# A change to a kernel

A Trainium2 kernel in raw Bass. Each change is traced through the code before it is run; then its result is given, and at the end why.

## The inputs

From the reference program:

~~~python
D_MODEL = 2048
BATCH = 1
SEQ = 512
DEPTH = 1
DEC_BATCH = 8
DEC_SEQ = 8
PAST_LEN = 2048
PAGE_SIZE = 128
N_HEADS = 8
QK_NOPE_DIM = 128
QK_ROPE_DIM = 64
V_HEAD_DIM = 128
Q_RANK = 512
KV_RANK = 256
MLA_WIDTH = N_HEADS * V_HEAD_DIM
MLA_SCALE = (QK_NOPE_DIM + QK_ROPE_DIM) ** -0.5
ROPE_THETA = 10000.0
Q_BLOCK = 128
POOL_GROUPS = 4
POOL_WINDOWS = (2, 4, 8, 16)
POOL_GROUP_DIM = 128
POOL_WIDTH = POOL_GROUPS * POOL_GROUP_DIM
POOL_STATE_LEN = 15
MEM_TOKENS = 256
MEM_HEADS = 4
MEM_HEAD_DIM = 128
MEM_WIDTH = MEM_HEADS * MEM_HEAD_DIM
D_MIX = MLA_WIDTH + POOL_WIDTH + MEM_WIDTH
D_IN = Q_RANK + KV_RANK + QK_ROPE_DIM + POOL_WIDTH + MEM_WIDTH + D_MIX
SPLIT_POINTS = (Q_RANK, Q_RANK + KV_RANK, Q_RANK + KV_RANK + QK_ROPE_DIM,
                Q_RANK + KV_RANK + QK_ROPE_DIM + POOL_WIDTH,
                Q_RANK + KV_RANK + QK_ROPE_DIM + POOL_WIDTH + MEM_WIDTH)
RMS_EPS = 1e-6
kernel_name = "hymba_mla_pool_memory_decode_step"
~~~

The reference program's inputs, by name, type and shape:

~~~text
x_prompt: float32 [1, 512, 2048]
x_sample: float32 [8, 8, 2048]
mem_prompt: float32 [1, 256, 2048]
cache_ckv: float32 [1, 160, 128, 256]
cache_krope: float32 [1, 160, 128, 64]
page_table: int32 [8, 16]
state_pool: float32 [1, 8, 15, 512]
cache_mem_k: float32 [1, 8, 256, 4, 128]
cache_mem_v: float32 [1, 8, 256, 4, 128]
attn_norm: float32 [1, 2048]
mem_norm: float32 [1, 2048]
w_in: float32 [1, 2048, 3904]
q_a_norm: float32 [1, 512]
w_q_b: float32 [1, 512, 8, 192]
kv_a_norm: float32 [1, 256]
w_k_b: float32 [1, 256, 8, 128]
w_v_b: float32 [1, 256, 8, 128]
w_pool: float32 [1, 4, 128, 128]
pool_scale: float32 [1, 512]
w_mem_kv: float32 [1, 2048, 1024]
w_out: float32 [1, 2048, 2048]
final_norm: float32 [2048]
~~~

## The kernel

This version passes the check below. Parts that the changes do not touch are left out, as marked.

~~~python
import math
from contextlib import ExitStack
import numpy as np
import concourse.bass as bass
from concourse import mybir
F32 = mybir.dt.float32
F32R = mybir.dt.float32r
I32 = mybir.dt.int32
ALU = mybir.AluOpType
ACT = mybir.ActivationFunctionType
AX = mybir.AxisListType.X
P = 128
D = 2048
SEQ = 512
DB, DS = 8, 8
NS = DB * DS
T = SEQ + NS
TH = T // 2
TT = 5
KD = D // P
PAST, PAGE = 2048, 128
NPAGE = PAST // PAGE
NH, NOPE, ROPE, DV = 8, 128, 64, 128
QR, KVR = 512, 256
KV = KVR + ROPE
SCALE = (NOPE + ROPE) ** -0.5
GR, GW, STATE = 4, (2, 4, 8, 16), 15
# ... lines 28 to 30 left out
EPS = 1e-6
MEM_UNITS = KD
KV_UNITS, KV_K = 6, 3
UU, QA, PGATE, GATE, QM = range(0, 4), (4, 5, 6, 11), range(7, 11), range(12, 24), range(24, 28)
FEATS, FRONT = 28, 12
# ... lines 36 to 42 stand in the diff
ULEN = UPAD + SEQ + DB * (STATE + DS)
UEXT = STATE + DS
def f32(ap):
    return ap.bitcast(F32)
def product(pe, out, a, b, start, stop):
    pe.matmul(out, a[0], b[0], start=start, stop=False)
    pe.matmul(out, a[0], b[1], start=False, stop=False)
# ... lines 50 to 55 stand in the diff
    with nc.sbuf_tensor(f"{name}_below", [P, max(below, 4) // 4], F32):
        if below:
            with nc.sbuf_tensor(name, shape, dtype) as one:
                return one
    with nc.sbuf_tensor(name, shape, dtype) as one:
# ... lines 61 to 63 left out
        self.nc, self.at = nc, start
# ... lines 65 to 71 left out
    def sem(self, name):
        one = self.held.enter_context(self.nc.semaphore(name))
        self.used.append(one)
        return one
# ... lines 76 to 83 left out
def rsqrt(dve, link, v, root, t, out):
    link(dve.reciprocal(out, root))
    link(dve.tensor_tensor(t, out, out, ALU.mult))
    link(dve.tensor_tensor(t, t, v, ALU.mult))
    link(dve.tensor_scalar(t, t, -0.5, 1.5, ALU.mult, ALU.add))
    link(dve.tensor_tensor(out, out, t, ALU.mult))
def load_units(sp, a, s, u0, u1):
    for u in range(u0, u1):
# ... lines 92 to 123 stand in the diff
        sem = s.sem
        xraw, xhi, xlo, gx = s.xraw, s.xhi, s.xlo, s.gx
        at = Map(nc, 0)
        memkv, xnat = at("memkv", [P, 2, 2 * MW]), at("x_nat", [P, 2, D])
        gmem, rm = at("g_mem", [P, KD]), at("rm", [P, 16])
# ... lines 129 to 152 stand in the diff
        kv_z, kv_sq, kv_n, rope, prep = sem("p_kvz"), sem("p_kvsq"), sem("p_kvn"), sem("p_rope"), sem("p_prep")
# ... lines 154 to 168 stand in the diff
                def x_chunk(c):
                    k0, k1 = X_CHUNKS[c]
# ... lines 171 to 186 stand in the diff
                for dst, src in ((psc[:], a["pool_scale_c"]),
                                 (icnt[:], a["inv_count"]), (cos[:], a["cos_t"]), (sin[:], a["sin_t"]),
# ... lines 189 to 205 stand in the diff
                        (a["o_ckv_p"].rearrange("(i p) c -> p i c", p=P), s.kvn[:, 0:4, 0:KVR]),
                        (a["o_kr_p"].rearrange("(i p) c -> p i c", p=P), s.kvn[:, 0:4, KVR:KV]),
# ... lines 208 to 214 stand in the diff
                    sp.dma_start(a["o_pool_s"][b, STATE - DS:STATE, :],
                                 xnat[DS * b:DS * b + DS, 1, 0:GR * P]).then_inc(out, 16)
                for g in range(GR):
                    load_units(sp, a, s, BASE + 18 + 2 * g, BASE + 20 + 2 * g)
                    sp.wait_ge(gated, 2 * g + 2)
# ... lines 220 to 223 left out
            def _(pool):
                pool.memset(s.ident[:], 0.0).then_inc(ident, 1)
                pool.memset(s.ones[:], 1.0).then_inc(ident, 1)
                pool.memset(rx[:], 1.0).then_inc(prep, 1)
                pool.memset(s.kvn[:, 4, :], 0.0).then_inc(prep, 1)
                pool.wait_ge(ident, 2)
                pool.affine_select(out=s.ident[:], in_=s.ident[:], compare_op=ALU.not_equal, fill=1.0,
                                   base=0, pattern=[[-1, P]], channel_multiplier=1).then_inc(ident, 1)
                pool.wait_ge(kv_z, TT)
# ... lines 233 to 240 left out
                pool.tensor_tensor(k1, t[0], t[1], ALU.subtract).then_inc(rope, 1)
                pool.tensor_tensor(k2, t[2], t[3], ALU.add).then_inc(rope, 1)
                pool.wait_ge(st_in, 16)
                pool.memset(U[:, :, 0:UPAD], 0.0).then_inc(prep, 1)
                for g in range(GR):
                    src = s0[:, DB * STATE * g:DB * STATE * (g + 1)].rearrange("p (b t) -> p b t", t=STATE)
                    pool.tensor_copy(by_seq(U[:, g, :])[:, :, 0:STATE], src).then_inc(prep, 1)
                n = 0
                for g in range(GR):
                    pool.wait_ge(u_ready, 4 * (g + 1))
                    if g == 0:
                        pool.wait_ge(prep, 3 + GR)
# ... lines 253 to 255 left out
                    lo = 0
                    for level in range(g + 1):
                        sh = 1 << level
                        lo += sh
                        pool.tensor_tensor(nxt[:, lo:ULEN], cur[:, lo:ULEN], cur[:, lo - sh:ULEN - sh],
                                           ALU.add).then_inc(win, 1)
# ... lines 262 to 264 left out
                for g, j in enumerate(PGATE):
# ... lines 266 to 270 left out
                    pool.tensor_tensor(v, po[:, g, :], th[:], ALU.mult).then_inc(gated, 1)
                pool.wait_ge(gated, 2 * GR)
            @block.scalar
            def _(act):
                def row_source(r):
                    return a["x"][P * r:P * r + rows(r), :] if r < TT else a["mem"][P * (r - TT):P * (r - TT) + P, :]
                def row_count(r):
                    return rows(r) if r < TT else P
                def load_row(r):
                    act.dma_start(xnat[0:row_count(r), r % 2, :], row_source(r)).then_inc(xn[r % 2], 16)
                def square_row(r):
                    m = row_count(r)
                    act.wait_ge(xn[r % 2], 16 * (r // 2 + 1))
                    e = xnat[0:m, r % 2, :]
                    total = rx[0:m, 0, r:r + 1] if r < TT else rm[0:m, r - TT:r - TT + 1]
                    act.activation(e, e, ACT.Square, accum_out=total).then_inc(sq, 1)
# ... lines 287 to 335 stand in the diff
                    if j == 7:
                        act.wait_ge(tail, 1)
                        act.activation(xnat[0:STATE, 0, 0:GR * P], k4[0:STATE, 2, :], ACT.Copy).then_inc(tail_sb, 1)
                        act.activation(xnat[0:NS, 1, 0:GR * P], k4[0:NS, 3, :], ACT.Copy).then_inc(tail_sb, 1)
                    if j in PGATE:
                        g = j - PGATE[0]
# ... lines 342 to 344 left out
                        act.activation(th[:], gt[:, g % GT, :], ACT.Sigmoid).then_inc(bent, 1)
                act.wait_ge(bent, GR)
            @block.vector
            def _(dve):
                n = [0]
                def link(ins):
                    n[0] += 1
                    ins.then_inc(chain, 1)
                    dve.wait_ge(chain, n[0])
                l = [0]
                def m_link(ins):
# ... lines 356 to 419 stand in the diff
                    u = BASE + 2 * j + 2
                    split_lo(dve, s, u, u + 2)
                    dve.wait_ge(s.w_used, u)
                    acc = zacc(j)
# ... lines 424 to 439 stand in the diff
                            dve.wait_ge(s.spilled[q % GT], 16 * (q // GT))
# ... lines 441 to 447 stand in the diff
                        dve.wait_ge(win, (g + 1) * (g + 2) // 2)
                        sm = (s0, s1)[g % 2]
                        if g:
                            dve.wait_ge(pooled, g)
                        dve.scalar_tensor_tensor(out=wide[:, 0:SEQ], in0=sm[:, UPAD:UPAD + SEQ], scalar=1.0 / GW[g],
                                                 in1=U[:, g, UPAD:UPAD + SEQ], op0=ALU.mult, op1=ALU.subtract).then_inc(chain, 1)
                        n[0] += 1
                        link(dve.scalar_tensor_tensor(out=wide[:, SEQ:T].rearrange("p (b t) -> p b t", t=DS),
                                                      in0=by_seq(sm)[:, :, STATE:UEXT], scalar=1.0 / GW[g],
                                                      in1=by_seq(U[:, g, :])[:, :, STATE:UEXT], op0=ALU.mult, op1=ALU.subtract))
                        link(dve.tensor_tensor(wide[:, 0:UPAD], sm[:, UPAD:2 * UPAD], icnt[:, g, :], ALU.mult))
                        link(dve.tensor_tensor(wide[:, 0:UPAD], wide[:, 0:UPAD], U[:, g, UPAD:2 * UPAD], ALU.subtract))
                        link(dve.tensor_copy(dhi[:], wide[:, 0:T]))
# ... lines 461 to 478 stand in the diff
                    for i in range(2):
                        x = (mhi[:, k, P * i:P * i + P], mlo[:, k, P * i:P * i + P])
                        if k == 0 and i == 1:
                            pe.wait_ge(kv_raw, 1)
# ... lines 483 to 515 stand in the diff
                        for g in range(GR):
                            pe.transpose(k4[0:STATE, 2, P * g:P * g + P], U[:, g, UPAD + SEQ - STATE:UPAD + SEQ], s.ident[:])
# ... lines 518 to 529 stand in the diff
                        last.then_inc(pooled, 1)
def z_evacs(j):
    return j - min(j, GR)
def evacuated(pe, z_out, u_ready, j):
    if j in UU:
        pe.wait_ge(u_ready, 4 * (j + 1))
# ... lines 536 to 548 left out
FIRST = BASE + 2 * FRONT
# ... lines 550 to 553 left out
def middle_stage(nc, a, s):
    with ExitStack() as ctx:
        sem = s.sem
        xhi, xlo, rbc, gt, th = s.xhi, s.xlo, s.rbc, s.gt, s.th
        at = Map(nc, 0)
# ... lines 559 to 579 left out
        at = Map(nc, kr_raw + 2 * 4 * 4 * KW)
        sq, v, root, r = at("zq_sq", [P, 4, T]), at("qv", [P, T]), at("qroot", [P, T]), at("qr", [P, T])
        rt = place(nc, kr_raw + 2 * 4 * 4 * KW, "rope_tmp", [NS, 4, NH * 32])
        at = Map(nc, v_raw)
        wqn, wqr, wkt = at("wqn", [P, 4, NH * NOPE]), at("wqr", [P, 4, NH * ROPE]), at("wkt", [P, NH, KVR])
        qn, qrt = at("qn_s", [P, NH * NS]), at("qr_tok", [NS, NH, 2 * ROPE])
        at = Map(nc, kr_raw)
# ... lines 587 to 590 left out
        at = Map(nc, kr_raw)
        s.wqr_lo = at("wqr_lo", [P, 4, NH * ROPE], F32R)
        at.at = kr_raw + 8 * NH * ROPE * 4
# ... lines 594 to 598 left out
        squared, summed, chain, rooted, normed = sem("q_sq"), sem("q_sum"), sem("q_chain"), sem("q_root"), sem("q_norm")
# ... lines 600 to 603 left out
        half, z_out, bent, gated = sem("f_half"), sem("f_zout"), sem("f_bent"), sem("f_gated")
# ... lines 605 to 612 left out
        def by_seq(ap, par):
            return ap.rearrange("p (h b t) -> p b h t", h=NH, b=DB)[:, par::2, :, :]
        def hl(ap, part, par):
            lo = NS * (part ^ par)
            return ap[:, par::2, lo:lo + NS].rearrange("p b (h t) -> p b h t", h=NH)
        def mine(b, part):
            lo = NS * ((b % 2) ^ part)
# ... lines 620 to 626 left out
        with nc.Block() as block:
            @block.sync
            def _(sp):
                page = {}
                def load_keys(n):
                    if n >= KRING:
                        sp.wait_ge(sc_ps, n - KRING + 1)
                    for j in range(4):
                        page[n, j] = sp.value_load(pages[0:1, 4 * n + j:4 * n + j + 1], min_val=0, max_val=a["cache"].shape[0] - 1)
                        sp.dma_start(kraw[:, n % KRING, j, :],
                                     a["cache"][bass.ds(page[n, j], 1), :, KVR:PW].rearrange("o p c -> (o p) c")).then_inc(k_in[n % KRING], 16)
                def load_values(m):
                    if m >= VRING:
                        sp.wait_ge(pv, m - VRING + 1)
                    for j in range(4):
                        sp.dma_start(vraw[:, m % VRING, j, :],
                                     a["cache"][bass.ds(page.pop((m, j)), 1), :, 0:KVR].rearrange("o p c -> (o p) c")).then_inc(v_in[m % VRING], 16)
                def store_gate(j):
                    if j in GATE:
                        q = j - GATE[0]
                        sp.wait_ge(gated, q + 1)
                        sp.dma_start(s.spill[GATE_TILE[q + GR]], gt[:, gate_slot(j), :]).then_inc(s.spilled[gate_slot(j)], 16)
# ... lines 649 to 655 left out
                for dst, src in ((gq, a["q_a_norm_c"]), (cs, a["cos_t"][0:NS, 4, :]), (sn, a["sin_t"][0:NS, 4, :])):
                    sp.dma_start(dst[:], src).then_inc(tab, 16)
# ... lines 658 to 780 left out
            def _(dve):
# ... lines 782 to 791 left out
                def fill(p0, p1):
                    for p in range(p0, p1):
# ... lines 794 to 799 left out
                        if p % 4 >= 2:
# ... lines 801 to 804 left out
                            acc = z[:, (2 * j + hf) % 3, 0:TH]
# ... lines 806 to 869 left out
                for n_ in range(STEPS):
# ... lines 871 to 873 left out
                    if n_ < QUADS:
# ... lines 875 to 878 left out
                        dve.tensor_tensor_reduce(out=sc[at, 512 * q:512 * q + 512], in0=p_s[at, n_ % 2, :],
                                                 in1=low[at, :], scale=1.0, scalar=-3.0e38, op0=ALU.add, op1=ALU.max,
                                                 accum_out=mx[at, q:q + 1]).then_inc(sc_sb, 1)
# ... lines 882 to 885 left out
                    if q == 0 and b < DB:
                        dve.wait_ge(tail_low, b + 1)
                        tlink(dve.tensor_tensor(ttmp[at, :], p_m[at, 0:NS], ttmp[at, :], ALU.add))
                        dve.tensor_tensor_reduce(out=sc[at, PAST:KEYS], in0=ttmp[at, :], in1=msk[at, NS - DS - DS * b:2 * NS - DS - DS * b],
                                                 scale=1.0, scalar=-3.0e38, op0=ALU.add, op1=ALU.max,
                                                 accum_out=mx[at, 4:5]).then_inc(tail_sb, 1)
# ... lines 892 to 1081 left out
def attention_stage(nc, a, s):
    with ExitStack() as ctx:
        sem = s.sem
        W = HEAD_W
        wr, wl = s.wqk, s.wqk_lo
        at = Map(nc, 0)
# ... lines 1088 to 1100 left out
        at = Map(nc, s.early[1])
# ... lines 1102 to 1106 left out
        at = Map(nc, operands)
        qmh, qml = at("qm_hi", [P, MH, SEQ], F32R), s.qm_lo
        kmh, kml = at("km_hi", [P, MH, MT], F32R), at("km_lo", [P, MH, MT], F32R)
        at = Map(nc, s.early[0])
# ... lines 1111 to 1113 left out
        at = Map(nc, 0)
# ... lines 1115 to 1125 left out
        w_hi, w_lo, qk_ps, qk_hi, qk_lo = sem("a_whi"), sem("a_wlo"), sem("a_qkps"), sem("a_qkhi"), sem("a_qklo")
# ... lines 1127 to 1168 left out
        with nc.Block() as block:
            @block.sync
            def _(sp):
                def load_units(u0, u1):
                    for u in range(u0, u1):
                        g, v = divmod(u, 8)
                        b = 4 * g + v % 4
                        src = a["mem_kt"][b] if v < 4 else a["mem_v"][b]
                        if g:
                            sp.wait_ge(u_used, v + 1)
                        sp.dma_start(unit(u), src).then_inc(u_in[v], 16)
# ... lines 1180 to 1211 left out
            def _(act):
                def latents(k):
                    act.activation(qah[:, k, :], s.zq[:, k, 0:SEQ], ACT.Copy).then_inc(qa_hi, 1)
# ... lines 1215 to 1218 left out
                def rope_high(i):
                    rows = slice(P * i, P * i + P)
# ... lines 1221 to 1234 left out
                def exps(h, i):
                    act.wait_ge(nmax, 4 * h + i + 1)
                    act.activation(p_rows(h, i), p_rows(h, i), ACT.Exp, bias=st[:, h % 2, 0, i:i + 1], scale=-1.0,
                                   accum_out=st[:, h % 2, 1, i:i + 1]).then_inc(exped, 1)
# ... lines 1239 to 1256 left out
                def m_exps(n):
# ... lines 1258 to 1262 left out
                    for i in range(4):
                        act.activation(m_probs(n)[:, i, :], m_scores(i), ACT.Exp, bias=mst[:, n % 2, 1, i:i + 1], scale=MSCALE,
                                       accum_out=mst[:, n % 2, 2, i:i + 1]).then_inc(m_exp, 1)
# ... lines 1266 to 1372 left out
                def latents(k):
                    dve.wait_ge(qa_hi, k + 1)
                    dve.tensor_tensor(qal[:, k, 0:SEQ], s.zq[:, k, 0:SEQ], f32(qah[:, k, :]), ALU.subtract).then_inc(qa_lo, 1)
# ... lines 1376 to 1818 left out
        sem = s.sem
# ... lines 1820 to 1826 left out
        acc = ctx.enter_context(nc.psum_tensor("y_acc", [P, 8, 512], F32))
        landed = [sem(f"y_in{i}") for i in range(ORAW)]
        x_in, g_in, m_hi, m_lo, w_hi, w_lo, used = sem("y_x"), sem("y_g"), sem("y_mhi"), sem("y_mlo"), sem("y_whi"), sem("y_wlo"), sem("y_used")
        lowd, added, squared, chain, root, scaled, out = sem("y_low"), sem("y_added"), sem("y_sq"), sem("y_chain"), sem("y_root"), sem("y_scaled"), s.stored[2]
# ... lines 1831 to 1841 left out
        def rows(i):
            return P if i < TT - 1 else NS
# ... lines 1844 to 1995 left out
        sem = s.sem
        always = lambda n: ctx.enter_context(nc.semaphore(n))
        s.stored = [always(f"stored_{n}") for n in ("memory", "latents", "outputs")]
        s.w_landed = [always(f"w_landed{i}") for i in range(RAW)]
        s.w_hi, s.w_lo, s.w_used = always("w_hi_done"), always("w_lo_done"), always("w_used")
# ... lines 2001 to 2003 left out
        s.ident, s.ones = sb("ident", [P, P]), sb("ones", [P, P])
        s.xraw, s.xlo = place(nc, 0, "x_raw", [P, KD, T]), place(nc, 0, "x_lo", [P, KD, T], F32R)
# ... lines 2006 to 2062 left out
    w_kv = np.zeros((KV_UNITS * KV_K * P, KV), np.float32)
    w_kv[:D] = w[:, QR:QR + KV]
    w_kv = w_kv.reshape(KV_UNITS, KV_K, P, KV).transpose(0, 2, 1, 3).reshape(KV_UNITS, P, KV_K * KV)
# ... lines 2066 to 2073 left out
    w_feat = np.stack(feats).reshape(FEATS, 2, 8, P, P).transpose(0, 1, 3, 2, 4).reshape(2 * FEATS, P, 8 * P)
# ... lines 2075 to 2109 left out
~~~

## The check

Each version is built for the chip and then run in the instruction-level simulator with its race detector on. The run must end, and the outputs must be finite and agree with the reference within bounds. A version can fail by a data race, a semaphore race, a deadlock, NaN or inf, wrong values, a read of memory that it has not written, or a refusal by the build. The simulator fills memory that was never written with NaN and refuses most reads of bytes that still belong to an earlier tile.

## Change 1, to the kernel above

~~~diff
--- before.py
+++ after.py
@@ -36,7 +36,8 @@
 BASE = KV_UNITS + MEM_UNITS
 UNITS = BASE + 2 * FEATS
 SLOT = 1024
-RAW, SPL = 4, 2
+RAW, SPL, HI = 4, 2, 3
+MIXED = MEM_UNITS // 2
 GATE_TILE = list(range(8, 12)) + list(range(0, 8)) + list(range(12, 16))
 GT = 3
 UPAD = 16
@@ -50,6 +51,10 @@
     return pe.matmul(out, a[1], b[0], start=False, stop=stop)
 def kv_rows(c):
     return range(KV_K * c, min(KV_K * c + KV_K, KD))
+def mem_unit(k):
+    return KV_UNITS + 3 * (k // 2) + k % 2
+def feat_unit(p):
+    return KV_UNITS + 3 * p + 2 if p < MIXED else BASE + p
 def unit_width(u):
     return KV * len(kv_rows(u)) if u < KV_UNITS else SLOT
 def place(nc, below, name, shape, dtype=F32):
@@ -92,32 +97,41 @@
         if u >= RAW:
             sp.wait_ge(s.w_used, u - RAW + 1)
         dst = s.wraw[:, u % RAW, 0:unit_width(u)]
+        i, r = divmod(u - KV_UNITS, 3)
         if u < KV_UNITS:
             src = a["w_kv"][u][:, 0:unit_width(u)]
-        elif u < BASE:
-            src = a["w_mem_kv"][P * (u - KV_UNITS):P * (u - KV_UNITS) + P, :]
+        elif i >= MIXED:
+            src = a["w_feat"][u - BASE]
+        elif r == 2:
+            src = a["w_feat"][i]
         else:
-            src = a["w_feat"][u - BASE]
+            src = a["w_mem_kv"][P * (2 * i + r):P * (2 * i + r) + P, :]
         sp.dma_start(dst, src).then_inc(s.w_landed[u % RAW], 16)
-def split_hi(act, s, u0, u1):
+def hi_slot(s, u):
+    n = (u + HI - 1) % HI if u < FIRST else u % SPL
+    return s.whi[:, n, :] if n < SPL else s.whx[:]
+def hi_free(eng, s, u):
+    before = u - (HI if u < FIRST + SPL else SPL)
+    if before >= 0:
+        eng.wait_ge(s.w_used, before + 1)
+def split_hi(act, s, u0, u1, lo=0):
     for u in range(u0, u1):
         act.wait_ge(s.w_landed[u % RAW], 16 * (u // RAW + 1))
-        if u >= SPL:
-            act.wait_ge(s.w_used, u - SPL + 1)
+        hi_free(act, s, u)
         w = unit_width(u)
-        act.activation(s.whi[:, u % SPL, 0:w], s.wraw[:, u % RAW, 0:w], ACT.Copy).then_inc(s.w_hi, 1)
-def split_lo(dve, s, u0, u1):
+        act.activation(hi_slot(s, u)[:, lo:w], s.wraw[:, u % RAW, lo:w], ACT.Copy).then_inc(s.w_hi, 1)
+def split_lo(dve, s, u0, u1, lo=0):
     for u in range(u0, u1):
         dve.wait_ge(s.w_hi, u + 1)
         w = unit_width(u)
-        dve.tensor_tensor(s.wlo[:, u % RAW, 0:w], s.wraw[:, u % RAW, 0:w], f32(s.whi[:, u % SPL, 0:w]),
+        dve.tensor_tensor(s.wlo[:, u % RAW, lo:w], s.wraw[:, u % RAW, lo:w], f32(hi_slot(s, u)[:, lo:w]),
                           ALU.subtract).then_inc(s.w_lo, 1)
 def wait_split(pe, s, u):
     pe.wait_ge(s.w_hi, u + 1)
     pe.wait_ge(s.w_lo, u + 1)
 def split_pair(s, u):
-    return s.whi[:, u % SPL, :], s.wlo[:, u % RAW, :]
-X_CHUNKS = ((0, 2), (2, 4), (4, 8), (8, 12), (12, 16))
+    return hi_slot(s, u), s.wlo[:, u % RAW, :]
+X_CHUNKS = ((0, 1), (1, 2), (2, 4), (4, 8), (8, 12), (12, 16))
 ROWS = TT + 2
 def front_stage(nc, a, s):
     with ExitStack() as ctx:
@@ -129,24 +143,28 @@
         wpr, wph, wpl = at("w_pool_raw", [P, GR, P]), at("w_pool_hi", [P, GR, P], F32R), at("w_pool_lo", [P, GR, P], F32R)
         gkv, cos, sin = at("g_kv", [P, KVR]), at("cos", [P, TT, 32]), at("sin", [P, TT, 32])
         icnt, psc, rx = at("inv_count", [P, GR, UPAD]), at("pool_scale", [P, GR]), at("rx", [P, 8, TT])
+        s.whx = at("w_hi_more", [P, SLOT], F32R)
+        U = at("u_ext", [P, GR, ULEN])
         mem = at.at
         mraw, mhi = at("mem_raw", [P, KD, MT]), at("mem_hi", [P, KD, MT], F32R)
         mlo = place(nc, mem, "mem_lo", [P, KD, MT], F32R)
         at = Map(nc, mem)
         dhi, dlo = at("diff_hi", [P, T], F32R), at("diff_lo", [P, T], F32R)
         po = at("pool_out", [P, GR, T])
+        xs = s.zq_lo[:].rearrange("p k t -> p (k t)")[:, 0:KD * 2 * NS].rearrange("p (k t) -> p k t", k=KD)
+        wins = s.qm[:].rearrange("p h t -> p (h t)")
+        s0, s1 = wins[:, 0:ULEN], wins[:, ULEN:2 * ULEN]
+        us = wins[:, 2 * ULEN:2 * ULEN + GR * NS].rearrange("p (g t) -> p g t", g=GR)
         rbc, gt, th = s.rbc, s.gt, s.th
         wide = gt[:].rearrange("p a t -> p (a t)")
         z = ctx.enter_context(nc.psum_tensor("z_acc", [P, 2, 2, 512], F32))
         k4 = ctx.enter_context(nc.psum_tensor("kv_acc", [P, 4, 512], F32))
-        U, us = at("u_ext", [P, GR, ULEN]), at("u_new", [P, GR, NS])
-        s0, s1 = at("win_0", [P, ULEN])[:], at("win_1", [P, ULEN])[:]
         def by_seq(ap):
             return ap[:, UPAD + SEQ:ULEN].rearrange("p (b t) -> p b t", t=UEXT)
         def halves(ap):
             return ap.rearrange("p (a b) -> p a b", a=2)
         xt_landed, memx = [sem(f"p_xt{i}") for i in range(len(X_CHUNKS))], [sem(f"p_memx{i}") for i in range(4)]
-        x_hi, m_hi, m_lo, gx_in, kv_raw = sem("p_xhi"), sem("p_mhi"), sem("p_mlo"), sem("p_gx"), sem("p_kvraw")
+        x_hi, m_hi, m_lo, gx_in, gx0_in, kv_raw = sem("p_xhi"), sem("p_mhi"), sem("p_mlo"), sem("p_gmem"), sem("p_gx"), sem("p_kvraw")
         m_chain, m_root, evac, evac_v, ident = sem("p_mchain"), sem("p_mroot"), sem("p_evac"), sem("p_evac_v"), sem("p_ident")
         tab, xn = sem("p_tables"), [sem("p_xn0"), sem("p_xn1")]
         x_lo, sq, chain, root = sem("p_xlo"), sem("p_sq"), sem("p_chain"), sem("p_root")
@@ -154,15 +172,19 @@
         diag, bc, bc_out, z_out = sem("p_diag"), sem("p_bc"), sem("p_bc_out"), sem("p_z_out")
         u_ready, win, diff, pooled, pool_out = sem("p_u"), sem("p_win"), sem("p_diff"), sem("p_pooled"), sem("p_pool_out")
         tail, tail_sb, st_in = sem("p_tail"), sem("p_tail_sb"), sem("p_state_in")
+        w0_in, w0_hi, w0_lo, xs_hi, xs_lo, kv_low = sem("p_w0in"), sem("p_w0hi"), sem("p_w0lo"), sem("p_xshi"), sem("p_xslo"), sem("p_kvlow")
         wp_in, wp_hi, wp_lo, bent, gated, out = sem("p_wp_in"), sem("p_wp_hi"), sem("p_wp_lo"), sem("p_bent"), sem("p_gated"), s.stored[1]
         def rows(i):
             return P if i < TT - 1 else NS
         def kv_bank(i):
-            return k4[:, i, 0:KV] if i < 4 else z[0:NS, 1, 0, 0:KV]
+            return k4[:, i, 0:KV] if i < 4 else z[:, 1, 0, 0:KV]
         def m_acc(i, j):
             return z[:, i, j, :]
         def zacc(j):
-            return z[:, j % 2, :, 0:TH] if j else k4[:, 0:2, 0:TH]
+            return z[:, j % 2, :, 0:TH] if j >= GR else k4[:, 2 * (j % 2):2 * (j % 2) + 2, 0:TH]
+        def unit_rows(c):
+            rows_ = kv_rows(c)
+            return slice(rows_[0], rows_[-1] + 1)
         with nc.Block() as block:
             @block.sync
             def _(sp):
@@ -171,16 +193,16 @@
                     sp.dma_start(xraw[:, k0:k1, :], a["xT"][:, k0:k1, :]).then_inc(xt_landed[c], 16)
                 def mem_chunk(c):
                     sp.dma_start(mraw[:, 4 * c:4 * c + 4, :], a["memT"][:, 4 * c:4 * c + 4, :]).then_inc(memx[c], 16)
-                sp.dma_start(gx[:], a["attn_norm_c"]).then_inc(gx_in, 16)
                 x_chunk(0)
-                load_units(sp, a, s, 0, 1)
+                sp.dma_start(s.wraw[:, 0, KV:unit_width(0)], a["w_kv"][0][:, KV:unit_width(0)]).then_inc(s.w_landed[0], 16)
+                x_chunk(1)
+                x_chunk(2)
+                load_units(sp, a, s, 1, 2)
+                x_chunk(3)
+                load_units(sp, a, s, 2, 4)
+                x_chunk(4)
                 sp.dma_start(gmem[:], a["mem_norm_c"]).then_inc(gx_in, 16)
-                x_chunk(1)
-                load_units(sp, a, s, 1, 2)
-                x_chunk(2)
-                load_units(sp, a, s, 2, 4)
-                x_chunk(3)
-                x_chunk(4)
+                x_chunk(5)
                 load_units(sp, a, s, 4, 5)
                 mem_chunk(0)
                 load_units(sp, a, s, 5, 6)
@@ -189,17 +211,16 @@
                                  (gkv[:], a["kv_a_norm"].to_broadcast([P, KVR]))):
                     sp.dma_start(dst, src).then_inc(tab, 16)
                 sp.dma_start(wpr[:], a["w_pool_t"]).then_inc(wp_in, 16)
-                for c in range(1, 4):
-                    load_units(sp, a, s, KV_UNITS + 2 * c - 2, KV_UNITS + 2 * c)
-                    mem_chunk(c)
-                load_units(sp, a, s, KV_UNITS + 6, BASE + 2)
-                sp.wait_ge(s.w_used, BASE)
                 sp.dma_start(s0[:, 0:GR * DB * STATE], a["state_t"]).then_inc(st_in, 16)
+                for i in range(MIXED):
+                    if i in (1, 3, 5):
+                        mem_chunk((i + 1) // 2)
+                    load_units(sp, a, s, mem_unit(2 * i), feat_unit(i) + 1)
+                load_units(sp, a, s, BASE + MIXED, BASE + MIXED + RAW - 1)
                 sp.wait_ge(evac, 2)
                 sp.wait_ge(evac_v, 2)
                 sp.dma_start(a["o_mk"].rearrange("(i p) c -> p i c", p=P), memkv[:, :, 0:MW]).then_inc(s.stored[0], 16)
                 sp.dma_start(a["o_mv"].rearrange("(i p) c -> p i c", p=P), memkv[:, :, MW:2 * MW]).then_inc(s.stored[0], 16)
-                load_units(sp, a, s, BASE + 2, BASE + 10)
                 sp.wait_ge(kv_n, TT)
                 sp.wait_ge(rope, 6)
                 for dst, src in (
@@ -208,7 +229,7 @@
                         (a["o_ckv_s"], s.kvn[0:NS, 4, 0:KVR]), (a["o_kr_s"], s.kvn[0:NS, 4, KVR:KV]),
                         (a["o_pool_s"][:, 0:STATE - DS, :], a["state_pool"][:, DS:STATE, :])):
                     sp.dma_start(dst, src).then_inc(out, 16)
-                load_units(sp, a, s, BASE + 10, BASE + 18)
+                load_units(sp, a, s, BASE + MIXED + RAW - 1, BASE + 18)
                 sp.wait_ge(tail_sb, 2)
                 sp.dma_start(a["o_pool_p"], xnat[0:STATE, 0, 0:GR * P]).then_inc(out, 16)
                 for b in range(DB):
@@ -287,49 +308,68 @@
                     act.wait_ge(sq, r + 1)
                     if r + 2 < ROWS:
                         load_row(r + 2)
-                act.wait_ge(gx_in, 32)
+                def memory_hi(k):
+                    act.wait_ge(memx[k // 4], 16)
+                    act.activation(mhi[:, k, :], mraw[:, k, :], ACT.Identity, scale=gmem[:, k:k + 1]).then_inc(m_hi, 1)
+                    split_hi(act, s, mem_unit(k), mem_unit(k) + 1)
+                act.dma_start(gx[:], a["attn_norm_c"]).then_inc(gx0_in, 16)
+                act.dma_start(s.wraw[:, 0, 0:KV], a["w_kv"][0][:, 0:KV]).then_inc(w0_in, 16)
                 act.wait_ge(prep, 1)
+                act.activation(rx[:, 2, :], rx[:, 0, :], ACT.Sqrt).then_inc(root, 1)
+                act.wait_ge(w0_in, 16)
+                act.activation(hi_slot(s, 0)[:, 0:KV], s.wraw[:, 0, 0:KV], ACT.Copy).then_inc(w0_hi, 1)
+                act.wait_ge(gx0_in, 16)
                 for c, (k0, k1) in enumerate(X_CHUNKS):
                     act.wait_ge(xt_landed[c], 16)
                     for k in range(k0, k1):
-                        if k % KV_K == 0:
+                        if k == 1:
+                            split_hi(act, s, 0, 1, KV)
+                        elif k and k % KV_K == 0:
                             split_hi(act, s, k // KV_K, k // KV_K + 1)
                         act.activation(xhi[:, k, :], xraw[:, k, :], ACT.Identity, scale=gx[:, k:k + 1]).then_inc(x_hi, 1)
                         if k in (3, 4):
                             load_row(k - 3)
+                        if k % KV_K == KV_K - 1 or k == KD - 1:
+                            act.wait_ge(x_hi, k + 1)
+                            part = unit_rows(k // KV_K)
+                            act.activation(xs[:, part, 0:NS], f32(xhi[:, part, SEQ:T]), ACT.Copy).then_inc(xs_hi, 1)
                         if k >= 8 and k % 2 == 0:
                             square_row(k // 2 - 4)
-                for k in range(KD):
-                    act.wait_ge(memx[k // 4], 16)
-                    act.activation(mhi[:, k, :], mraw[:, k, :], ACT.Identity, scale=gmem[:, k:k + 1]).then_inc(m_hi, 1)
-                    split_hi(act, s, KV_UNITS + k, KV_UNITS + k + 1)
-                    if k in (0, 2, 4):
-                        square_row(4 + k // 2)
-                    if k == 9:
+                act.wait_ge(gx_in, 16)
+                for i in range(MIXED):
+                    memory_hi(2 * i)
+                    if i == 1:
+                        act.wait_ge(chain, 1)
+                        act.activation(rx[:, 2, :], rx[:, 1, :], ACT.Sqrt).then_inc(root, 1)
+                    memory_hi(2 * i + 1)
+                    if i == 0:
+                        act.wait_ge(s.w_used, KV_UNITS)
+                        act.activation(th[0:NS, 0:KV], kv_bank(4)[NS:2 * NS], ACT.Copy).then_inc(kv_low, 1)
+                    split_hi(act, s, feat_unit(i), feat_unit(i) + 1)
+                    if i < 3:
+                        square_row(4 + i)
+                    if i == 2:
+                        for r in range(TT):
+                            act.wait_ge(kv_z, r + 1)
+                            n = rows(r)
+                            act.activation(th[0:n, 0:KVR], s.kvn[0:n, r, 0:KVR], ACT.Square,
+                                           accum_out=rx[0:n, 4, r:r + 1]).then_inc(kv_sq, 1)
+                            act.wait_ge(kv_sq, r + 1)
+                    if i == 3:
+                        act.wait_ge(m_chain, 1)
+                        act.activation(rm[:, 4:6], rm[:, 2:4], ACT.Sqrt).then_inc(m_root, 1)
+                        act.wait_ge(chain, 1 + 5 + 1)
+                        act.activation(rx[:, 6, :], rx[:, 5, :], ACT.Sqrt).then_inc(root, 1)
+                    if i == 4:
                         act.wait_ge(wp_in, 16)
                         act.activation(wph[:], wpr[:], ACT.Copy).then_inc(wp_hi, 1)
-                    if k == 2:
-                        act.wait_ge(chain, 1)
-                        act.activation(rx[:, 2, :], rx[:, 1, :], ACT.Sqrt).then_inc(root, 1)
-                    if k == 6:
-                        act.wait_ge(m_chain, 1)
-                        act.activation(rm[:, 4:6], rm[:, 2:4], ACT.Sqrt).then_inc(m_root, 1)
-                    if k == 4:
-                        for i in range(TT):
-                            act.wait_ge(kv_z, i + 1)
-                            n = rows(i)
-                            act.activation(th[0:n, 0:KVR], s.kvn[0:n, i, 0:KVR], ACT.Square,
-                                           accum_out=rx[0:n, 4, i:i + 1]).then_inc(kv_sq, 1)
-                            act.wait_ge(kv_sq, i + 1)
-                    if k == 7:
-                        act.wait_ge(chain, 1 + 5 + 1)
-                        act.activation(rx[:, 6, :], rx[:, 5, :], ACT.Sqrt).then_inc(root, 1)
-                split_hi(act, s, BASE, BASE + 1)
-                act.wait_ge(s.w_used, BASE)
+                act.wait_ge(s.w_used, mem_unit(KD - 1) + 1)
                 act.wait_ge(m_chain, 6)
-                for i in (1, 0):
+                for i in range(2):
                     act.activation(memkv[:, i, MW:2 * MW], m_acc(i, 1), ACT.Copy, scale=rm[:, 8 + i:9 + i]).then_inc(evac_v, 1)
-                split_hi(act, s, BASE + 1, BASE + 2)
+                for j in range(GR - 1, FRONT):
+                    u = BASE + 2 * j + 2
+                    split_hi(act, s, u, u + 2)
                 for j in range(FRONT):
                     u = BASE + 2 * j + 2
                     split_hi(act, s, u, u + 2)
@@ -356,64 +396,89 @@
                     l[0] += 1
                     ins.then_inc(m_chain, 1)
                     dve.wait_ge(m_chain, l[0])
+                dve.wait_ge(w0_hi, 1)
+                dve.tensor_tensor(s.wlo[:, 0, 0:KV], s.wraw[:, 0, 0:KV], f32(hi_slot(s, 0)[:, 0:KV]), ALU.subtract).then_inc(w0_lo, 1)
                 for k in range(KD):
-                    if k % KV_K == 0:
+                    if k == 1:
+                        split_lo(dve, s, 0, 1, KV)
+                    elif k and k % KV_K == 0:
                         split_lo(dve, s, k // KV_K, k // KV_K + 1)
                     dve.wait_ge(x_hi, k + 1)
                     dve.scalar_tensor_tensor(out=xlo[:, k, :], in0=xraw[:, k, :], scalar=gx[:, k:k + 1],
                                              in1=f32(xhi[:, k, :]), op0=ALU.mult, op1=ALU.subtract).then_inc(x_lo, 1)
+                    if k % KV_K == KV_K - 1 or k == KD - 1:
+                        dve.wait_ge(x_lo, k + 1)
+                        part = unit_rows(k // KV_K)
+                        dve.tensor_copy(xs[:, part, NS:2 * NS], f32(xlo[:, part, SEQ:T])).then_inc(xs_lo, 1)
                 def memory(k):
                     dve.wait_ge(m_hi, k + 1)
                     dve.scalar_tensor_tensor(out=mlo[:, k, :], in0=mraw[:, k, :], scalar=gmem[:, k:k + 1],
                                              in1=f32(mhi[:, k, :]), op0=ALU.mult, op1=ALU.subtract).then_inc(m_lo, 1)
-                    split_lo(dve, s, KV_UNITS + k, KV_UNITS + k + 1)
-                memory(0)
-                dve.wait_ge(prep, 2)
-                dve.wait_ge(s.w_used, KV_UNITS)
-                for i in (4, 0, 1, 2, 3):
-                    dve.tensor_copy(s.kvn[0:rows(i), i, :], kv_bank(i)[0:rows(i)]).then_inc(kv_raw, 1)
-                for k in range(1, KD):
-                    memory(k)
-                    if k == 10:
-                        dve.wait_ge(wp_hi, 1)
-                        dve.tensor_tensor(wpl[:], wpr[:], f32(wph[:]), ALU.subtract).then_inc(wp_lo, 1)
-                    if k == 1:
+                    split_lo(dve, s, mem_unit(k), mem_unit(k) + 1)
+                def u_evac(g):
+                    dve.wait_ge(s.w_used, feat_unit(2 * g + 1) + 1)
+                    acc = zacc(g)
+                    if g == 0:
+                        dve.wait_ge(prep, 3 + GR)
+                    dve.tensor_tensor(U[:, g, UPAD:UPAD + TH], acc[:, 0, :], rbc[:, 0, :], ALU.mult).then_inc(u_ready, 1)
+                    dve.tensor_tensor(U[:, g, UPAD + TH:UPAD + SEQ], acc[:, 1, 0:SEQ - TH], rbc[:, 1, 0:SEQ - TH],
+                                      ALU.mult).then_inc(u_ready, 1)
+                    dve.tensor_tensor(by_seq(U[:, g, :])[:, :, STATE:UEXT],
+                                      acc[:, 1, SEQ - TH:TH].rearrange("p (b t) -> p b t", t=DS),
+                                      rbc[:, 1, SEQ - TH:TH].rearrange("p (b t) -> p b t", t=DS), ALU.mult).then_inc(u_ready, 1)
+                    dve.tensor_tensor(us[:, g, :], acc[:, 1, SEQ - TH:TH], rbc[:, 1, SEQ - TH:TH], ALU.mult).then_inc(u_ready, 1)
+                for i in range(MIXED):
+                    memory(2 * i)
+                    memory(2 * i + 1)
+                    if i == 0:
+                        dve.wait_ge(prep, 2)
+                        dve.wait_ge(s.w_used, KV_UNITS)
+                        dve.wait_ge(kv_low, 1)
+                        dve.tensor_tensor(s.kvn[0:NS, 4, :], kv_bank(4)[0:NS], th[0:NS, 0:KV], ALU.add).then_inc(kv_raw, 1)
+                        for r in range(4):
+                            dve.tensor_copy(s.kvn[:, r, :], kv_bank(r)).then_inc(kv_raw, 1)
+                    if i == 2:
+                        dve.wait_ge(bc, 1)
+                        dve.tensor_copy(rbc[:].rearrange("p a b -> p (a b)"), k4[:, 2:4, :].rearrange("p a b -> p (a b)")[:, 0:T]).then_inc(bc_out, 1)
+                        dve.wait_ge(bc_out, 1)
+                    if i and i % 2 == 0:
+                        u_evac(i // 2 - 1)
+                    split_lo(dve, s, feat_unit(i), feat_unit(i) + 1)
+                    if i == 0:
                         dve.wait_ge(sq, TT)
                         link(dve.tensor_scalar(rx[:, 1, :], rx[:, 0, :], 1.0 / D, EPS, ALU.mult, ALU.add))
-                    if k == 3:
-                        dve.wait_ge(root, 1)
+                    if i == 1:
+                        dve.wait_ge(root, 2)
                         rsqrt(dve, link, rx[:, 1, :], rx[:, 2, :], rx[:, 7, :], rx[:, 3, :])
                         dve.wait_ge(ident, 3)
-                        for i in range(TT):
-                            dve.tensor_scalar(wide[:, P * i:P * i + P], s.ident[:], rx[:, 3, i:i + 1], None, ALU.mult).then_inc(diag, 1)
+                        for r in range(TT):
+                            dve.tensor_scalar(wide[:, P * r:P * r + P], s.ident[:], rx[:, 3, r:r + 1], None, ALU.mult).then_inc(diag, 1)
                         dve.wait_ge(kv_raw, TT)
-                        for i in range(TT):
-                            m = rows(i)
-                            dve.tensor_scalar(s.kvn[0:m, i, :], s.kvn[0:m, i, :], rx[0:m, 3, i:i + 1], None, ALU.mult).then_inc(kv_z, 1)
-                    if k == 5:
+                        for r in range(TT):
+                            m = rows(r)
+                            dve.tensor_scalar(s.kvn[0:m, r, :], s.kvn[0:m, r, :], rx[0:m, 3, r:r + 1], None, ALU.mult).then_inc(kv_z, 1)
+                    if i == 2:
                         dve.wait_ge(sq, ROWS)
                         m_link(dve.tensor_scalar(rm[:, 2:4], rm[:, 0:2], 1.0 / D, EPS, ALU.mult, ALU.add))
                         dve.wait_ge(kv_sq, TT)
                         link(dve.tensor_scalar(rx[:, 5, :], rx[:, 4, :], 1.0 / KVR, EPS, ALU.mult, ALU.add))
-                    if k == 8:
+                    if i == 3:
                         dve.wait_ge(m_root, 1)
                         rsqrt(dve, m_link, rm[:, 2:4], rm[:, 4:6], rm[:, 6:8], rm[:, 8:10])
-                        dve.wait_ge(root, 2)
+                        dve.wait_ge(root, 3)
                         rsqrt(dve, link, rx[:, 5, :], rx[:, 6, :], rx[:, 7, :], rx[:, 4, :])
                         dve.wait_ge(tab, 16 * 5)
-                        for i in range(TT):
-                            dve.scalar_tensor_tensor(out=s.kvn[:, i, 0:KVR], in0=s.kvn[:, i, 0:KVR], scalar=rx[:, 4, i:i + 1],
+                        for r in range(TT):
+                            dve.scalar_tensor_tensor(out=s.kvn[:, r, 0:KVR], in0=s.kvn[:, r, 0:KVR], scalar=rx[:, 4, r:r + 1],
                                                      in1=gkv[:], op0=ALU.mult, op1=ALU.mult).then_inc(kv_n, 1)
-                split_lo(dve, s, BASE, BASE + 1)
-                dve.wait_ge(bc, 1)
-                dve.tensor_copy(rbc[:].rearrange("p a b -> p (a b)"), k4[:, 2:4, :].rearrange("p a b -> p (a b)")[:, 0:T]).then_inc(bc_out, 1)
-                dve.wait_ge(bc_out, 1)
-                dve.wait_ge(s.w_used, BASE)
-                for i in (1, 0):
+                    if i == 4:
+                        dve.wait_ge(wp_hi, 1)
+                        dve.tensor_tensor(wpl[:], wpr[:], f32(wph[:]), ALU.subtract).then_inc(wp_lo, 1)
+                dve.wait_ge(s.w_used, mem_unit(KD - 1) + 1)
+                for i in range(2):
                     dve.tensor_scalar(memkv[:, i, 0:MW], m_acc(i, 0), rm[:, 8 + i:9 + i], None, ALU.mult).then_inc(evac, 1)
-                split_lo(dve, s, BASE + 1, BASE + 2)
-                for j in range(FRONT):
-                    g = j - UU[0] - 4
+                for j in range(GR - 1, FRONT):
+                    g = j - UU[0] - 5
                     if 0 <= g < GR:
                         dve.wait_ge(pooled, g + 1)
                         dve.tensor_scalar(halves(po[:, g, :]), k4[:, 0:2, 0:TH], psc[:, g:g + 1], None, ALU.mult).then_inc(pool_out, 1)
@@ -424,16 +489,7 @@
                     if j in QA:
                         dve.tensor_tensor(halves(s.zq[:, QA.index(j), :]), acc, rbc[:], ALU.mult).then_inc(z_out, 1)
                     elif j in UU:
-                        g = j - UU[0]
-                        if g == 0:
-                            dve.wait_ge(prep, 3 + GR)
-                        dve.tensor_tensor(U[:, g, UPAD:UPAD + TH], acc[:, 0, :], rbc[:, 0, :], ALU.mult).then_inc(u_ready, 1)
-                        dve.tensor_tensor(U[:, g, UPAD + TH:UPAD + SEQ], acc[:, 1, 0:SEQ - TH], rbc[:, 1, 0:SEQ - TH],
-                                          ALU.mult).then_inc(u_ready, 1)
-                        dve.tensor_tensor(by_seq(U[:, g, :])[:, :, STATE:UEXT],
-                                          acc[:, 1, SEQ - TH:TH].rearrange("p (b t) -> p b t", t=DS),
-                                          rbc[:, 1, SEQ - TH:TH].rearrange("p (b t) -> p b t", t=DS), ALU.mult).then_inc(u_ready, 1)
-                        dve.tensor_tensor(us[:, g, :], acc[:, 1, SEQ - TH:TH], rbc[:, 1, SEQ - TH:TH], ALU.mult).then_inc(u_ready, 1)
+                        u_evac(j - UU[0])
                     else:
                         q = j - PGATE[0]
                         if q >= GT:
@@ -441,7 +497,7 @@
                         elif q == 0:
                             dve.wait_ge(diff, GR)
                         dve.tensor_tensor(halves(gt[:, q % GT, :]), acc, rbc[:], ALU.mult).then_inc(z_out, 1)
-                    g = j - UU[0] - 2
+                    g = j - UU[0] - 3
                     if 0 <= g < GR:
                         if g == 0:
                             dve.wait_ge(rope, 6)
@@ -461,18 +517,25 @@
                         dve.tensor_tensor(dlo[:], wide[:, 0:T], f32(dhi[:]), ALU.subtract).then_inc(diff, 1)
             @block.tensor
             def _(pe):
-                for u in range(KV_UNITS):
-                    wait_split(pe, s, u)
-                    w = split_pair(s, u)
+                def latents(u):
+                    w = [[v[:, KV * kk:KV * kk + KV] for v in split_pair(s, u)] for kk in range(KV_K)]
                     for kk, k in enumerate(kv_rows(u)):
+                        if k == 0:
+                            pe.wait_ge(w0_hi, 1)
+                            pe.wait_ge(w0_lo, 1)
+                        else:
+                            wait_split(pe, s, u)
                         pe.wait_ge(x_lo, k + 1)
-                        for i in range(TT):
-                            m = rows(i)
-                            last = product(pe, kv_bank(i)[0:m], (xhi[:, k, P * i:P * i + m], xlo[:, k, P * i:P * i + m]),
-                                           [v[:, KV * kk:KV * kk + KV] for v in w], k == 0, k == KD - 1)
+                        for i in range(4):
+                            product(pe, kv_bank(i), (xhi[:, k, P * i:P * i + P], xlo[:, k, P * i:P * i + P]), w[kk], k == 0, k == KD - 1)
+                    pe.wait_ge(xs_hi, u + 1)
+                    pe.wait_ge(xs_lo, u + 1)
+                    for kk, k in enumerate(kv_rows(u)):
+                        pe.matmul(kv_bank(4), xs[:, k, :], w[kk][0], start=k == 0, stop=False)
+                        last = pe.matmul(kv_bank(4), xs[:, k, :], w[kk][1], start=False, stop=k == KD - 1)
                     last.then_inc(s.w_used, 1)
-                for k in range(KD):
-                    u = KV_UNITS + k
+                def memory(k):
+                    u = mem_unit(k)
                     pe.wait_ge(m_lo, k + 1)
                     wait_split(pe, s, u)
                     w = split_pair(s, u)
@@ -483,33 +546,46 @@
                         for j in range(2):
                             last = product(pe, m_acc(i, j), x, [v[:, MW * j:MW * j + MW] for v in w], k == 0, k == KD - 1)
                     last.then_inc(s.w_used, 1)
-                    if k == 13:
+                def half(p):
+                    u = feat_unit(p)
+                    acc = zacc(p // 2)
+                    wait_split(pe, s, u)
+                    w = split_pair(s, u)
+                    for kk in range(8):
+                        k = 8 * (p % 2) + kk
+                        wk = [v[:, P * kk:P * kk + P] for v in w]
+                        for th_ in range(2):
+                            last = product(pe, acc[:, th_, :], wk,
+                                           (xhi[:, k, TH * th_:TH * th_ + TH], xlo[:, k, TH * th_:TH * th_ + TH]),
+                                           k == 0, k == KD - 1)
+                    last.then_inc(s.w_used, 1)
+                for u in range(KV_UNITS):
+                    latents(u)
+                for i in range(MIXED):
+                    if i == 2:
                         pe.wait_ge(diag, TT)
-                        pe.wait_ge(kv_raw, TT)
                         zf = k4[:, 2:4, :].rearrange("p a b -> p (a b)")
-                        for i in range(TT):
-                            last = pe.matmul(zf[:, P * i:P * i + rows(i)], s.ones[:], wide[:, P * i:P * i + rows(i)],
+                        for r in range(TT):
+                            last = pe.matmul(zf[:, P * r:P * r + rows(r)], s.ones[:], wide[:, P * r:P * r + rows(r)],
                                              start=True, stop=True)
                         last.then_inc(bc, 1)
-                for j in range(FRONT):
-                    if j == 1:
-                        pe.wait_ge(evac, 2)
-                        pe.wait_ge(evac_v, 2)
-                    elif j >= 3:
+                    memory(2 * i)
+                    memory(2 * i + 1)
+                    if i == 0:
+                        pe.wait_ge(kv_raw, TT)
+                    elif i == 2:
+                        pe.wait_ge(bc_out, 1)
+                    elif i % 2 == 0:
+                        pe.wait_ge(u_ready, 4 * (i // 2 - 1))
+                    half(i)
+                for j in range(GR, FRONT):
+                    if j < GR + 2:
+                        pe.wait_ge(evac, j - GR + 1)
+                        pe.wait_ge(evac_v, j - GR + 1)
+                    else:
                         evacuated(pe, z_out, u_ready, j - 2)
-                    acc = zacc(j)
-                    for half in range(2):
-                        u = BASE + 2 * j + half
-                        wait_split(pe, s, u)
-                        w = split_pair(s, u)
-                        for kk in range(8):
-                            k = 8 * half + kk
-                            wk = [v[:, P * kk:P * kk + P] for v in w]
-                            for th_ in range(2):
-                                last = product(pe, acc[:, th_, :], wk,
-                                               (xhi[:, k, TH * th_:TH * th_ + TH], xlo[:, k, TH * th_:TH * th_ + TH]),
-                                               k == 0, k == KD - 1)
-                        last.then_inc(s.w_used, 1)
+                    half(2 * j)
+                    half(2 * j + 1)
                     if j == UU[-1] + 2:
                         pe.wait_ge(u_ready, 4 * GR)
                         pe.wait_ge(bc_out, 1)
@@ -518,12 +594,14 @@
                         for g in range(GR):
                             last = pe.transpose(k4[0:NS, 3, P * g:P * g + P], us[:, g, :], s.ident[:])
                         last.then_inc(tail, 1)
-                    g = j - UU[0] - 3
+                    g = j - UU[0] - 4
                     if 0 <= g < GR:
                         pe.wait_ge(wp_lo, 1)
                         pe.wait_ge(diff, g + 1)
                         if g:
                             pe.wait_ge(pool_out, g)
+                        else:
+                            pe.wait_ge(u_ready, 4 * (GR - 1))
                         for th_ in range(2):
                             last = product(pe, k4[:, th_, 0:TH], (wph[:, g, :], wpl[:, g, :]),
                                            (dhi[:, TH * th_:TH * th_ + TH], dlo[:, TH * th_:TH * th_ + TH]), True, True)
~~~

### Trace

1. Hunks in order.
- Constants: `HI = 3`, `MIXED = 8`; new `mem_unit`, `feat_unit` (units 6 to 29 interleave two memory units and one feature unit).
- `load_units` sources; `hi_slot`/`hi_free` (third high slot `s.whx`); `lo` arguments; `X_CHUNKS` has six chunks.
- Buffers: `U` moved, `xs` over `s.zq_lo`, `s0`, `s1`, `us` over `s.qm`; new semaphores; `kv_bank(4)` is 128 partitions; `zacc` uses `k4` for j < 4.
- SP: unit 0 split over two queues, `state_t` load moved, new load order, ranges end at `BASE + 18` as before.
- ACT: new prologue, `xs` copies, mixed loop, a new `for j in range(GR - 1, FRONT)` loop placed before the unchanged `for j in range(FRONT)` loop.
- DVE: `xs` low copies, `u_evac`, mixed loop, tail loop from j = 3, lags 3 and 5.
- PE: `latents`, `memory`, `half`, broadcast at i = 2, loop from j = 4, pool product lag 4.

2. Numbers. `BASE = 6 + 16 = 22`, `UNITS = 78`, `FIRST = 22 + 24 = 46`. `mem_unit(0..3)` = 6, 7, 9, 10; `mem_unit(15)` = 6 + 21 + 1 = 28. `feat_unit(0)` = 8, `feat_unit(7)` = 29, `feat_unit(8)` = 30. In `load_units`, u = 8 gives i = 0, r = 2, feature 0; u = 30 gives i = 8, so `u - BASE` = 8. Units and sources agree.

3. Do the three high slots collide? `(u + 2) % 3` gives 2, 0, 1, 2 for u = 0 to 3, and `before = u - 3` is the previous user. For u = 46, slot 0, previous user 43; for 47, slot 1, previous user 44; for 48, slot 0, previous user 46. Each is what `s.w_used` is asked for. `wlo` slot u % 4 was last used by u - 4, covered by the same wait through `w_hi`.

4. Unit 0. SP increments `w_landed[0]` by 16 for columns 320 and up; ACT loads 0 to 319 onto `w0_in`. Thus `split_hi(act, s, 0, 1, KV)` waits for 16, its own part only, and PE waits `w0_hi`, `w0_lo` for k = 0 and `wait_split` for k = 1. The pieces are disjoint and each is waited for.

5. Does `kv_bank(4)` on 128 partitions of `z` bank (1, 0) clash with the memory accumulators? `xs` holds high columns 0:64 and low columns 64:128; `xs_hi`, `xs_lo` reach u + 1 for each unit (k = 2, 5, 8, 11, 14, 15 make six). ACT copies the lower half after `w_used >= 6`, DVE adds after `kv_low`, and PE enters `m_acc(1, ...)` only after `pe.wait_ge(kv_raw, 1)`. ACT gets there with `memory_hi(1)` on unit 7, which needs `w_used >= 5`. No cycle, no overlap.

6. `k4` banks. `half(0)` waits `kv_raw >= 5`, so banks 0 to 3 are drained. The broadcast at i = 2 writes banks 2 and 3 while group 0 sits in 0 and 1; `half(2)` waits `bc_out`. `half(4)` waits `u_ready >= 4`, `half(6)` waits 8. `u_evac(3)` runs at DVE j = 3 after `w_used >= 30`, exactly unit 29 done. Bank use is ordered.

7. Aliases. `ULEN` = 16 + 512 + 184 = 712; 2 x 712 + 256 = 1680 columns of `s.qm`; `xs` takes 2048 columns of `s.zq_lo`. The declarations of both are left out, so size and dtype stay open.

8. `prep >= 7` in `u_evac(0)`: memsets of `rx`, `kvn`, `U` and four copies give 7; Pool needs `kv_z >= 5` (DVE i = 1) and `st_in`, loaded before the mixed loop on SP. `root`: warm-up 1, then 2, then 3, matching the DVE waits. `chain` 1 is produced at DVE i = 0 after `sq >= 5`, and ACT's fifth square comes at i = 0, before its wait at i = 1.

9. The ACT tail. After the memory evacuation the new text reads
`for j in range(GR - 1, FRONT): u = BASE + 2 * j + 2; split_hi(act, s, u, u + 2)`
and then the context lines `for j in range(FRONT): u = BASE + 2 * j + 2; split_hi(act, s, u, u + 2)` remain. Is the second header really kept? The hunk header says 49 old and 68 new lines. The hunk has 20 context, 29 removed and 48 added lines: 49 and 68. Both loops exist. The body parts `if j == 7:` (tail copies) and the `PGATE` sigmoid belong to the second loop only.

10. Running the first loop: j = 3 splits 30, 31; j = 4 splits 32, 33; j = 7 splits 38, 39; j = 8 asks for u = 40. `act.wait_ge(s.w_landed[0], 16 * (40 // 4 + 1))` needs 176. Loads on slot 0 are units 0, 4, ..., 36, that is ten, or 160. Unit 40 must have been issued.

11. Who issues unit 40? SP runs `load_units(sp, a, s, BASE + MIXED + RAW - 1, BASE + 18)`, units 33 to 39, then `sp.wait_ge(tail_sb, 2)`, and only afterwards the loop `load_units(sp, a, s, BASE + 18 + 2 * g, ...)`, whose first unit is 40. `tail_sb` is incremented only by the two ACT copies under `if j == 7` in the second loop. ACT cannot reach them: its queue stands at the wait for unit 40. ACT waits for SP's load, SP waits for ACT's copies. Could the other loads help? ACT itself loads only rows, `gx` and the low part of unit 0, the last on `w0_in`. Nothing else touches `w_landed[0]` in this stage.

12. Does anything stop the first loop earlier? Units 30 to 32 are loaded right after the mixed ones. SP then needs `evac`, `evac_v`, `kv_n`, `rope`, all produced without the second loop. PE's tail transposes at j = 5 need `u_ready >= 16` and `bc_out`. So execution proceeds to the cycle. Had it passed, the second loop would split units 24 and up again and raise `w_hi` beyond one per unit, so waits such as `w_hi >= u + 1` would lose meaning; that is never met.

13. Remaining DVE and PE lags: diff product g at j = g + 3 on DVE, pool product at j = g + 4 on PE, evacuation at j = g + 5 on DVE; `pool_out` and `u_ready >= 12` guard banks 0 and 1. The tail transposes in banks 2 and 3 wait for `u_ready >= 16`. Consistent.

14. Weighing: the mixed schedule, slots and banks hold on the printed lines; the unseen declarations are a minor risk. The duplicated ACT loop makes a cycle between ACT at unit 40 and SP at `tail_sb` that holds on every schedule. The forecast is that the run, or the build if it looks for such cycles, ends in a deadlock.

Verdict before the run: it deadlocks (chance of passing: 3 in 100).

### Result

The version deadlocked.

~~~text
DeadlockException: Deadlock detected!
simulate(): machine quiescent with 13 timeline(s) still parked — deadlock:
  Core 0: ACT waits for SP, SP waits for ACT.
  Core 0: ACT is stuck at I-518 (EventSemaphore, just before kernel.py:122): w_landed0 (Sem103) is 160 and must be >= 176. SP I-168 (DMACopy, kernel.py:109) would add 16, but comes 9 instructions after I-158, where SP is stuck; 9 more instructions would add to it.
  Core 0: SP is stuck at I-158 (DMACopy, kernel.py:234): p_tail_sb (Sem160) is 0 and must be >= 2. ACT I-590 (Activation, kernel.py:378) would add 1, but comes 48 instructions after I-518, where ACT is stuck; 1 more instruction would add to it.
  Core 0: PL is stuck at I-247 (EventSemaphore, just before kernel.py:290): p_be
~~~

## Trying a fix

Steps 9 to 11 found it: `w_landed0` 160 of 176 is ACT's wait for unit 40, `p_tail_sb` 0 of 2 is SP's. The message is cut at `p_be`. The repair must leave one ACT split loop, from `GR - 1`, holding the tail copies.

~~~diff
--- before.py
+++ after.py
@@ -369,7 +369,4 @@
                     act.activation(memkv[:, i, MW:2 * MW], m_acc(i, 1), ACT.Copy, scale=rm[:, 8 + i:9 + i]).then_inc(evac_v, 1)
                 for j in range(GR - 1, FRONT):
-                    u = BASE + 2 * j + 2
-                    split_hi(act, s, u, u + 2)
-                for j in range(FRONT):
                     u = BASE + 2 * j + 2
                     split_hi(act, s, u, u + 2)
~~~

ACT now splits units 30 to 47 once each. At j = 7 it reaches units 38 and 39, then both tail copies, so SP can issue unit 40 before ACT needs it at j = 8. DVE's loop also starts at `GR - 1`, so `w_hi` and `w_lo` match. The left-out gate lines and the declarations behind `s.qm` and `s.zq_lo` remain the risk, as does a race in code the deadlock kept from running. A pass is more likely than not. Chance of passing: 82 in 100.

The patched version passed the check.

The pass confirms the single ACT loop from `GR - 1`: units 30 to 47 are each split once, and the tail copies come before the demand for unit 40. It does not test each hunk alone, and the patched version was not run on a chip. The patch cures the fault and gives up no part of the change: the mixed loads, the third high slot and the split first unit all stay.

## Why change 1 failed

The deciding rule shows in the message: each engine passes its waits in program order, so two engines that each wait for an increment that only the other can give, later on its queue, both stop. Before the change a single ACT loop made the tail copies at j = 7, ahead of its wait for unit 40. A chip would hang as well, because these are real semaphore waits.

The trace in hindsight. Steps 9 to 11 decided it and hold: step 9's line count shows that both loops exist, and step 11's pair of waits is the one that the message names.

The result confirms step 12's view that nothing stops the first loop earlier. The repeated split from unit 24, which step 12 also saw, was never reached, and the patched version does not have it. The pass supports the slot, bank and lag checks of steps 3 to 6, 8 and 13 in the simulator. Step 7 left the sizes and dtypes behind `s.zq_lo` and `s.qm` open, since their declarations are left out; the pass settles that doubt for the check.

To carry over. When a diff adds a loop header above an existing loop, check whether the old header remains, and run the new loop until it needs a load. Then list what the loading engine waits for first and whether that increment stands later on the waiting engine's own queue.
